# A change to a kernel

A Trainium2 kernel in raw Bass. Each change is traced through the code before it is run; then its result is given, and at the end why.

## The inputs

From the reference program:

~~~python
D_MODEL = 1024
BATCH = 1
SEQ = 512
DEPTH = 1
HEAD_DIM = 64
MIX_WIDTH = D_MODEL
ATTN_WIDTH = MIX_WIDTH // 2
FOURIER_WIDTH = MIX_WIDTH - ATTN_WIDTH
N_FOURIER_GROUPS = FOURIER_WIDTH // HEAD_DIM
N_Q_HEADS = ATTN_WIDTH // HEAD_DIM
Q_PER_KV = 4
N_KV_HEADS = N_Q_HEADS // Q_PER_KV
KV_WIDTH = N_KV_HEADS * HEAD_DIM
IN_PROJ_WIDTH = FOURIER_WIDTH + ATTN_WIDTH + 2 * KV_WIDTH
WINDOW = 128
BLOCK = 128
N_BUCKETS = 32
MAX_DISTANCE = 128
N_EXPERTS = 16
CAPACITY_FACTOR = 2
D_EXPERT = 1024
N_ADA = 6
EPS = 1e-6
DEPTH_2 = 2
BLOCK_Q = 128
NORM_EPS = 1e-6
MLA_HEADS = 8
MLA_Q_RANK = 256
MLA_KV_RANK = 128
MLA_NOPE = 64
MLA_ROPE = 32
MLA_V = 64
ROPE_BASE = 10000.0
DIFF_HEADS = 4
DIFF_QK = 64
DIFF_V = 2 * DIFF_QK
DIL_CONFIGS = ((128, 1), (512, 4), (2048, 16))
DIL_GROUPS = len(DIL_CONFIGS)
DIL_HEADS_PER_GROUP = 4
SB_HEADS = 4
D_FF = 2816
CONV_WIDTH = 3
EVEN_IN = sum(EVEN_SPLITS)
EVEN_OUT = MLA_HEADS * MLA_V + DIFF_HEADS * DIFF_V
SB_QKV = SB_HEADS * HEAD_DIM
def setup_inputs(seed=0):
    out = dict(first_inputs(seed))
    for name, value in second_inputs(seed + 1).items():
        if name != "x":
            out[name + "_2"] = value
    return out
def setup_inputs(seed=0):
    import zlib
    import numpy as np
    out = dict(_drawn_inputs(seed))
    spreads = {}
    factors = {'norm_mix_g': 8.0,
     'norm_ffn_g': 5.161,
     'b_fourier': 2.827,
     'q_norm_g': 8.0,
     'k_norm_g': 8.0,
     'sink': 8.0,
     'ev_cq_g_2': 6.716,
     'ev_ckv_g_2': 3.635,
     'ev_lam_k2_2': 34.176,
     'ffn_conv_b_2': 16.749,
     'ev_lam_q1_2': 8.0,
     'ev_lam_k1_2': 8.0,
     'ev_lam_q2_2': 5.296,
     'ev_subln_g_2': 8.0,
     'ev_post_g_2': 6.221,
     'od_pre_g_2': 5.303,
     'od_post_g_2': 6.708,
     'ffn_pre_g_2': 3.275,
     'ffn_post_g_2': 4.685}
    for name, (base, spread) in spreads.items():
        noise = np.random.default_rng([zlib.crc32(name.encode()), seed]).standard_normal(out[name].shape)
        drawn = base * np.exp(spread * noise) if base else spread * noise
        out[name] = __import__('jax').numpy.asarray(drawn.astype(out[name].dtype))
    for name, factor in factors.items():
        out[name] = (out[name] * factor).astype(out[name].dtype)
    return out
~~~

## The kernel

This version passes the check below. Parts that the changes do not touch are left out, as marked.

~~~python
import math
from contextlib import ExitStack
import numpy as np
import concourse.bass as bass
from concourse import mybir
F32 = mybir.dt.float32
F32R = mybir.dt.float32r
ALU = mybir.AluOpType
ACT = mybir.ActivationFunctionType
AX_X = mybir.AxisListType.X
P = 128
S = 512
TT = S // P
D = 1024
DT = D // P
HD = 64
EPS = 1e-6
NEG = -1e30
N_HEADS, KV_HEADS = 8, 2
# ... lines 20 to 35 left out
RING = 6
SLAB = 2048
# ... lines 38 to 48 left out
    at = {}
# ... lines 50 to 105 left out
    at, w = {}, 0
    for name, v in table.items():
        at[name] = (w, v.shape[1])
# ... lines 109 to 116 left out
def build(nc, t, out, CONST_AT):
    VEC = vec_columns()
    with ExitStack() as ctx:
# ... lines 120 to 122 left out
        def sem(name):
            if name not in sems:
                sems[name] = ctx.enter_context(nc.semaphore(name))
            return sems[name]
        def alias(name, shape, before=0, dtype=F32R):
            with ExitStack() as tmp:
                if before:
                    tmp.enter_context(nc.sbuf_tensor(f"{name}_before", [P, before], F32))
                return tmp.enter_context(nc.sbuf_tensor(name, shape, dtype))
# ... lines 132 to 135 left out
        xT = sb("xT", [P, DT, S])
        h_high = alias("h_high", [P, DT, S])
        hT = sb("hT", [P, DT, S])
        const = sb("const", [P, t["const"].shape[1]])
        vec = sb("vec", [P, len(VEC_GROUPS) * P])
        mod = sb("mod", [P, 48])
# ... lines 142 to 144 left out
        norm_area = alias("norm_area", [P, SLAB], dtype=F32)
        ff_split0 = alias("ff_split0", [P, 2, S])
        square = sb("square", [P, SQ, S])
        root = sb("root", [P, S])
        ff_split1 = alias("ff_split1", [P, 2, S])
        rstd = sb("rstd", [P, 2, S])
        normed = rstd
        WORK = 20000
        LOW_EV, LOW_OD, LOW_FF = 0, 2 * 6 * S + TT * 12 * HD + 4 * S + TT * SB_H * HD, (FT + 8) * S
        low_ev, low_od, low_ff = (alias(f"low_{n}", [P, DT, S], at) for n, at in (("ev", LOW_EV), ("od", LOW_OD), ("ff", LOW_FF)))
        MOE_AT = 7168 + 2 * DT * N_EXP + 3 * TT * N_EXP + N_EXP + TT + 8 + 3 * TT * P
# ... lines 156 to 161 stand in the diff
        bias_dram = nc.dram_tensor("bias_rows", (N_HEADS, BIAS_W), F32, kind="Internal").ap()
        def cst(name):
            a, w = CONST_AT[name]
# ... lines 165 to 167 left out
        assert CONST_AT["dil2"][0] + S == MASKS + SLAB
        ident, ones, head_ones = cst("ident"), cst("ones"), cst("head_ones")
        rel, causal = cst("rel"), cst("causal")
        ymix = hT
        def col(name, i=0):
            return vec[:, VEC[name] + i:VEC[name] + i + 1]
        class Area:
            def __init__(self, at=0):
                self.at = at
            def take(self, *shape):
                n = int(np.prod(shape))
                v = work[:, self.at:self.at + n]
                self.at += n
                assert self.at <= WORK, self.at
                if len(shape) == 1:
                    return v
                names = "abcd"[:len(shape)]
                return v.rearrange(f"p ({' '.join(names)}) -> p {' '.join(names)}",
                                   **{x: s for x, s in zip(names, shape)})
# ... lines 187 to 197 left out
        a = Area()
        x_tok = a.take(TT, D)
        vec_row = a.take(len(VEC_GROUPS), P)
        lam_b = a.take(4, HD)
# ... lines 202 to 207 stand in the diff
        k1 = a.take(S)
        v1 = a.take(TT, P)
        fold = a.take(2, 2, S)
        seq_dft = a.take(2, TT, SEQ_W)
        four_a = a.take(2, SEQ_W)
        chan_w = a.take(2, TT, P)
        bias1 = a.take(N_HEADS, 3 * P)
        wf = a.take(8 * HD)
        relb = a.take(N_HEADS)
        bias_row = a.take(BIAS_W)
        pt1 = a.take(2, 2, 3 * P)
        s_at = a.at
        bias_up = a.take(N_HEADS, 3 * P)
        s1 = Area(s_at).take(3, 2, 1 + 3 * P)
        a = Area()
        h_tok = a.take(TT, D)
        b = Area(a.at)
# ... lines 225 to 288 left out
        slabs = []
        MOE_N = 24 * PAIRS
        HIGH_SLOTS, TAIL_SLOTS, H_SLOTS = (RING, RING + 1), range(RING + 2, RING + 6), (RING + 6, RING + 7)
        CONST_SLOT, NORM_SLOT = RING + 8, RING + 9
        N_SLOTS = RING + 10
        EARLY = 6
        slot_loaded = [sem(f"slot{i}_loaded") for i in range(N_SLOTS)]
# ... lines 296 to 299 left out
        def slot_of(g):
            if g < EARLY:
                return (*TAIL_SLOTS, *HIGH_SLOTS)[g]
            if not moe_at or g < moe_at[0]:
                return (g - EARLY) % RING
            if g < moe_at[0] + MOE_N:
                return moe_slots[(g - moe_at[0]) % N_SLOTS]
            return late_slots[(g - moe_at[0] - MOE_N) % RING]
# ... lines 308 to 331 left out
        def viewed(words, shape):
            g = len(slabs)
            shape_of[g] = (words, shape)
            return shape(slab_view(g)[:, 0:words])
        def plan_cols(w, c0, n, used, count):
            kt = w.shape[0] // P
            v = viewed(kt * n, lambda x: x.rearrange("p (k n) -> p k n", k=kt))
            g = plan([(v, w[:, c0:c0 + n].rearrange("(k p) n -> p k n", p=P))], used, count)
            return g, v
        def plan_rows(w, k0, nk, used, count):
            n = w.shape[1]
            v = viewed(nk * n, lambda x: x.rearrange("p (k n) -> p k n", k=nk))
            g = plan([(v, w[k0 * P:(k0 + nk) * P, :].rearrange("(k p) n -> p k n", p=P))], used, count)
            return g, v
        def loaded(eng, g):
# ... lines 347 to 357 stand in the diff
            return len(split_slabs) - len(gvs)
        def high_of(n, words):
            return w_third[:, 0:words] if high_place[n] == 2 else w_high[:, high_place[n], 0:words]
        def halves(g):
            n = split_slabs.index(g)
            words, shape = shape_of[g]
            return shape(high_of(n, words)), shape(ring_low[:, slot_of(g), 0:words])
        def ready_pe(pe, g):
            if g in split_slabs:
                pe.wait_ge(sem("split_low"), split_slabs.index(g) + 1)
            else:
                loaded(pe, g)
        def split_act(act, n):
# ... lines 371 to 380 stand in the diff
            g = split_slabs[n]
            dve.wait_ge(sem("split_high"), n + 1)
            words = shape_of[g][0]
            dve.tensor_tensor(ring_low[:, slot_of(g), 0:words], slab_view(g)[:, 0:words], high_of(n, words).bitcast(F32),
                              ALU.subtract).then_inc(sem("split_low"), 1)
        w_ada = t["w_ada"][0]
        ada_w = []
        def plan_ada(c):
            for k in range(DT):
                v = slab_view(len(slabs))
                ada_w.append((plan([(v, w_ada[P * k:P * k + P, SLAB * c:SLAB * c + SLAB])], sem("ada_used"), len(ada_w) + 1), v))
        plan_ada(0)
        w_in = t["w_in"][0]
# ... lines 394 to 405 stand in the diff
            plan_ada(c)
        w_out = t["w_out"][0]
        out1_w = []
        for j in range(4):
            v = slab_view(len(slabs)).rearrange("p (k n) -> p k n", k=DT)
            cs = slice(256 * j, 256 * j + 256)
            pieces = [(v[:, 0:4, :], w_out[0:S, cs].rearrange("(k p) n -> p k n", p=P))]
            for b in range(2):
                r0 = S + 256 * b
                pieces.append((v[64 * b:64 * b + 64, 4:8, :],
                               w_out[r0:r0 + 256, cs].rearrange("(k p) n -> p k n", p=HD)))
            out1_w.append((plan(pieces, sem("out1_done"), 2 * (j + 1)), v))
        MOE_0 = len(slabs)
# ... lines 419 to 438 left out
        for m in range(MOE_N):
            v = slab_view(len(slabs)).rearrange("p (k n) -> p k n", k=2)
            moe_w.append((plan([(v, moe_source(m // 24, m % 24))], sem("moe_used"), m + 1), v))
        late_slots += sorted(range(RING), key=lambda n: slot_holds[n])
        high_free = [slot_holds[n] - MOE_0 + 1 for n in HIGH_SLOTS]
        ew = t["ev_w_in_2"][0]
        ev_cq = plan_cols(ew, 0, 256, sem("evin_done"), 2)
        ev_kv = plan_cols(ew, 256, 160, sem("evin_done"), 4)
        ev_dq = [plan_cols(ew, 416 + 256 * j, 256, sem("evin_done"), 4 + 2 * (j + 1)) for j in range(2)]
        ev_dk = [plan_cols(ew, 928 + 256 * j, 256, sem("evin_done"), 8 + 2 * (j + 1)) for j in range(2)]
        ev_dv = [plan_cols(ew, 1440 + 256 * j, 256, sem("evin_done"), 12 + TT * (j + 1)) for j in range(2)]
        ev_uq = plan_cols(t["ev_w_uq_2"][0], 0, 768, sem("mlaq_done"), MLA_H)
        ev_ukv = plan_cols(t["ev_w_ukv_2"][0], 0, 1024, sem("mlak_done"), MLA_H + TT)
        ev_out = [plan_cols(t["ev_w_out_2"][0], 256 * j, 256, sem("out2_done"), 2 * (j + 1)) for j in range(4)]
        def plan_ffn(i):
            up, down = [], []
            wu, wd = t["ffn_w_up_2"][i], t["ffn_w_down_2"][i]
            for j in range(FT):
# ... lines 457 to 459 left out
                up.append((plan(pieces, sem("up_done"), 2 * FT * i + 2 * (j + 1)), v))
            for j in range(FT // 2):
                down.append(plan_rows(wd, 2 * j, 2, sem("down_used"), FT * i + 2 * (j + 1)))
# ... lines 463 to 465 left out
        od_qk = [plan_cols(ow, 256 * j, 256, sem("odin_done"), 2 * (j + 1)) for j in range(6)]
        od_v = [plan_cols(ow, 1536 + 256 * j, 256, sem("odin_done"), 12 + TT * (j + 1)) for j in range(3)]
        od_sqk = [plan_cols(ow, 2304 + 256 * j, 256, sem("odin_done"), 24 + 2 * (j + 1)) for j in range(2)]
# ... lines 469 to 475 stand in the diff
        OD_SPLIT = split(OD_SLABS, third=2)
        UP_SPLIT[1], DOWN_SPLIT[1] = split(ffn_w[1][0], third=2), split(ffn_w[1][1])
        def half(v, i, n=HD):
            return v[n * (i % 2):n * (i % 2) + n]
        class Unit:
            def __init__(self, kind, segs, vals, out, pair, lead=0):
                self.kind, self.segs, self.vals, self.out, self.pair, self.lead = kind, segs, vals, out, pair, lead
                self.width = sum(w for _, w in segs)
# ... lines 484 to 522 left out
        class Attention:
# ... lines 524 to 541 left out
            def multiplied(self, u):
                return sem("att_pv"), self.first + u + 1
            def out(self, u):
# ... lines 545 to 547 left out
                return sem("att_out"), self.first - self.late0 + u + 1 - late
# ... lines 549 to 602 left out
        def attention_act(act, att):
            units, s = att.units, att.s
            n, u0 = len(units), att.first
            def exponents(u):
                act.wait_ge(sem("att_max"), u0 + u + 1)
                w = units[u].lead + units[u].width
                for r in range(2):
                    row = s[:, u % att.bufs, r, 0:w]
                    act.activation(row, row, ACT.Exp, bias=st_neg[:, u % 4, r:r + 1], accum_out=st_den[:, u % 4, r:r + 1])                       .then_inc(sem("att_exp"), 1)
            def turned(u):
                at = att.turned(u - 1)[1] if u else att.chunk0
                for c, (r, j0, m) in enumerate(units[u].chunks):
# ... lines 615 to 617 left out
                    act.activation(att.pt[u % 2][r][:, P * j0:P * (j0 + m)],
                                   bank[TURN_BANKS[(at + c - att.chunk0) % 2]][:, 0:P * m], ACT.Copy).then_inc(sem("att_pt"), 1)
            def out(u):
                o = bank[att.out_banks[u % len(att.out_banks)]]
                act.wait_ge(*att.multiplied(u))
                if units[u].kind == "late":
                    act.activation(spread_rec[:, u % 2, :], o[:, P:2 * P], ACT.Copy).then_inc(sem("att_spread"), 1)
                else:
                    act.activation(units[u].out, o[:, 0:P], ACT.Copy).then_inc(sem("att_out"), 1)
# ... lines 627 to 635 left out
        def attention_dve(dve, mark, att, before_unit=None):
# ... lines 637 to 640 left out
            for step in range(n + 3):
# ... lines 642 to 674 left out
                if 0 <= v < n and units[v].kind != "late":
# ... lines 676 to 678 left out
                    if x.kind == "minus":
# ... lines 680 to 682 left out
                        dve.scalar_tensor_tensor(p0, p1, rec[:, 1:2], p0, ALU.mult, ALU.add).then_inc(sem("att_probs"), 2)
# ... lines 684 to 692 left out
        BEFORE = {x[0]: tuple(sum(y[c] for y in NORMS[:i]) for c in range(1, 4)) for i, x in enumerate(NORMS)}
# ... lines 694 to 704 left out
        SUM_BANK, SPREAD_BANK = 6, 7
        def wide_step(name, what):
            (at,) = [e for e, steps in WIDE_STEPS.items() if what in steps[name]]
            steps = WIDE_STEPS[at]
            return sem(at), sum(len(steps[n]) for n in WIDE[:WIDE.index(name)]) + steps[name].index(what) + 1
# ... lines 710 to 712 left out
        def route_step(name):
            (at,) = [e for e, steps in ROUTE_STEPS.items() if name in steps]
            return sem(at), ROUTE_STEPS[at].index(name) + 1
        def scaled(name, n=1):
            return sem("norm_scaled"), BEFORE[name][2] + n
        X_TOKEN_BANK, OUT_TOKEN_BANK = ((7, 0), (1, 2)), ((3, 4), (5, 6))
        def added(name, k=DT):
            return sem("x_added"), DT * POST.index(name) + k
# ... lines 721 to 725 left out
        def rms_root(act, name, norms, n):
            act.wait_ge(sem("norm_summed"), BEFORE[name][0] + sum(len(x[0]) for x in norms[:n + 1]))
            if n >= 2:
                act.wait_ge(*scaled(name, n - 1))
            act.activation(rstd[:, n % 2, :], bank[6 + n % 2][:, :], ACT.Sqrt, scale=norms[n][2], bias=eps_col)\
               .then_inc(sem("norm_root"), 1)
        def rms_sum(pe, name, norms, n):
            s0, n0, _ = BEFORE[name]
            srcs, m, _ = norms[n]
# ... lines 735 to 748 left out
            e.then_inc(sem("norm_scaled"), 1)
        def wide_square(act, name, k, x):
            act.activation(squared(name, k), x, ACT.Square).then_inc(sem("wide_squared"), 1)
        def wide_part(act, name):
            act.wait_ge(*wide_step(name, "second"))
            act.activation(WIDE_PART, bank[SUM_BANK][:, :], ACT.Copy).then_inc(wide_step(name, "part")[0], 1)
        def wide_root(act, name):
            act.wait_ge(*wide_step(name, "sums"))
            act.activation(sqrt_col, bank[SUM_BANK][:, 0:TT], ACT.Sqrt, scale=1.0 / D, bias=eps_col)\
               .then_inc(wide_step(name, "root")[0], 1)
        def root_table(act):
            act.activation(idle_col, eps_col, ACT.Sqrt)
        def wide_keep(act, name):
            act.wait_ge(*wide_step(name, "spread"))
            act.activation(root[:, :], bank[SPREAD_BANK][:, :], ACT.Copy).then_inc(wide_step(name, "kept")[0], 1)
        def wide_sum(pe, name, ks):
            pe.wait_ge(sem("wide_squared"), DT * WIDE.index(name) + ks[-1] + 1)
# ... lines 766 to 769 left out
            mm.then_inc(wide_step(name, "first" if ks[0] == 0 else "second")[0], 1)
# ... lines 771 to 773 left out
        def token_sums(pe, name, last):
# ... lines 775 to 778 left out
            if last:
                pe.wait_ge(sem("wide_squared"), DT * WIDE.index(name) + DT)
# ... lines 781 to 784 left out
        def wide_inverse(dve, name):
            dve.wait_ge(*wide_step(name, "root"))
            dve.reciprocal(inverse_col, sqrt_col).then_inc(sem("wide_inverse"), 1)
        def inverted(name):
            return sem("wide_inverse"), WIDE.index(name) + 1
        def wide_spread(pe, name):
            pe.wait_ge(*inverted(name))
            for i in range(TT):
                mm = pe.matmul(bank[SPREAD_BANK][:, P * i:P * i + P], inverse_col[:, i:i + 1].to_broadcast([P, P]), ident, start=True,
                               stop=True)
            mm.then_inc(wide_step(name, "spread")[0], 1)
# ... lines 796 to 802 stand in the diff
            dve.wait_ge(*wide_step(name, "spread"))
            t0 = DT * POST.index(name)
            for k in range(DT + 1):
                if k < DT:
                    if k >= 2:
                        dve.wait_ge(*added(name, k - 1))
                    dve.scalar_tensor_tensor(normed[:, k % 2, :], src[:, k, :], gain(k), bank[SPREAD_BANK][:, :], ALU.mult, ALU.mult)\
# ... lines 810 to 814 left out
        def gained(name, k):
            return sem("x_gained"), DT * LATE.index(name) + k
        def gain_x_act(act, name, ready, gain, third, behind=0):
            root_table(act)
            for k in range(DT + behind):
                if k < DT:
                    act.wait_ge(*ready(k))
                    act.activation(h_high[:, k, :], xT[:, k, :], ACT.Copy, scale=gain(k)).then_inc(sem("x_gained"), 1)
# ... lines 823 to 835 left out
        def start_late_pe(pe, step, name, tiles, early, sums):
# ... lines 837 to 846 left out
            for k in range(DT):
                pe.wait_ge(*gained(name, k + 1))
                for i, (g, st, mv, m, w) in enumerate(tiles):
                    if k == 0:
                        pe.wait_ge(sem("split_high"), split_slabs.index(g) + 1)
# ... lines 852 to 857 left out
            for k in range(DT):
                pe.wait_ge(sem("x_low"), DT * LATE.index(name) + k + 1)
# ... lines 860 to 885 left out
        QK_AT = 2 * TT
        NORM_QK = [([x], head_ones, 1.0 / HD) for x in q1_tiles + [k1]]
        NORM_C = [([cq[:, 0, :], cq[:, 1, :]], ones, 1.0 / 256), ([ckv], ones, 1.0 / 128)]
        NORM_SUB = [([ymix[:, 4 + h, :]], ones, 1.0 / DIFF_V) for h in range(DIFF_H)]
        def project_pe(pe, name, banks, tiles, ready=None, within=None, after=None, started=0, skip=0):
            for i, (g, st, mv, m, w) in enumerate(tiles):
                if i < skip:
                    continue
                ready_pe(pe, g)
                if i >= len(banks):
                    pe.wait_ge(sem(f"{name}_copied"), i - len(banks) + 1)
                for kt in range(started if i < len(banks) else 0, len(st)):
                    if ready and i == 0:
                        pe.wait_ge(*ready(kt))
                    mm = pe.matmul(bank[banks[i % len(banks)]][0:m, 0:w], st[kt], mv[kt], start=(kt == 0),
                                   stop=(kt == len(st) - 1))
                    if within and i == len(tiles) - 1 and 2 * (kt + 1) == len(st):
                        within()
                mm.then_inc(sem(f"{name}_done"), 1)
                if after:
                    after(i)
        def start_pe(pe, banks, tiles, kts, after=None):
            for i, b in enumerate(banks):
                g, st, mv, m, w = tiles[i]
# ... lines 910 to 914 left out
        def features(gv, src, c0, n=P):
            g, v = gv
            kt = v.shape[1]
            return (g, [v[:, k, c0:c0 + n] for k in range(kt)], [src[:, k, :] for k in range(kt)], n, S)
        def tokens(gv, src, i, c0, n):
            g, v = gv
            kt = v.shape[1]
            return (g, [src[:, k, P * i:P * i + P] for k in range(kt)], [v[:, k, c0:c0 + n] for k in range(kt)], P, n)
        def three(w_hi, w_lo, x_hi, x_lo):
            return [(w_hi, x_hi), (w_lo, x_hi), (w_hi, x_lo)]
        def split_features(g, low, pick, kt=DT):
            hi, lo = halves(g)
            p = [x for k in range(kt) for x in three(pick(hi, k), pick(lo, k), h_high[:, k, :], low[:, k, :])]
            return (g, [x[0] for x in p], [x[1] for x in p], pick(hi, 0).shape[-1], S)
        def split_columns(gv, low, c0, n=P):
            return split_features(gv[0], low, lambda v, k: v[:, k, c0:c0 + n])
        def split_tokens(gv, low, i, c0, n):
            hi, lo = halves(gv[0])
            t = slice(P * i, P * i + P)
            p = [x for k in range(DT) for x in three(hi[:, k, c0:c0 + n], lo[:, k, c0:c0 + n], h_high[:, k, t], low[:, k, t])]
            return (gv[0], [x[1] for x in p], [x[0] for x in p], P, n)
        def copy_out(eng, name, i, nb, o, m, w, scale=1.0):
# ... lines 937 to 948 stand in the diff
        evin_out = ([(cq[:, 0, :], P, S), (cq[:, 1, :], P, S), (ckv, P, S), (kr[0:96], 96, S)]
                    + [(dq[:, h, :], P, S) for h in range(4)] + [(dk[:, h, :], P, S) for h in range(4)]
                    + [(dv[:, i, 256 * j:256 * j + 256], P, 256) for j in range(2) for i in range(TT)])
        odin_tiles = ([split_columns(gv, low_od, P * c) for gv in od_qk for c in range(2)]
                      + [split_tokens(gv, low_od, i, 0, 256) for gv in od_v for i in range(TT)]
                      + [split_columns(gv, low_od, P * c) for gv in od_sqk for c in range(2)]
                      + [split_tokens(od_sv, low_od, i, 0, 256) for i in range(TT)])
# ... lines 956 to 987 left out
        def sb_log_act(act, h):
# ... lines 989 to 997 left out
            act.activation(t, t, ACT.Ln, bias=1.0).then_inc(sem("sb_log"), 1)
# ... lines 999 to 1001 left out
        def sb_out_act(act, h):
            act.wait_ge(sem("sb_pv"), h + 1)
            act.activation(half(ymix, h)[:, 2 + h // 2, :], bank[4][0:HD, :], ACT.Copy).then_inc(sem("sb_out"), 1)
# ... lines 1005 to 1035 left out
        def ff_high_act(act, i, k):
# ... lines 1037 to 1039 left out
            act.activation(ff_half(k)[0], ff[:, k, :], ACT.Copy).then_inc(sem("ff_high"), 1)
        def ff_low_dve(dve, i, k):
            dve.wait_ge(sem("ff_high"), FT * i + k + 1)
            dve.tensor_tensor(ff_half(k)[1], ff[:, k, :], ff_half(k)[0].bitcast(F32), ALU.subtract).then_inc(sem("ff_low"), 1)
# ... lines 1044 to 1056 left out
        def _(sp):
            sp.dma_start(const[:, 0:FIRST], t["const"][:, 0:FIRST]).then_inc(sem("const_loaded"), 16)
            def load(g):
                pieces, _, _ = slabs[g]
                if before_in_slot[g] is not None:
                    _, used, count = slabs[before_in_slot[g]]
                    sp.wait_ge(used, count)
                for o, i in pieces:
                    sp.dma_start(o, i).then_inc(slot_loaded[slot_of(g)], 16)
            sp.dma_start(x_tok, t["x"][0].rearrange("(i p) d -> p i d", p=P)).then_inc(sem("x_loaded"), 16)
            for g in range(0, DT + 2):
                load(g)
            for c0, c1 in ((FIRST, MASKS), (MASKS + SLAB, t["const"].shape[1])):
                sp.dma_start(const[:, c0:c1], t["const"][:, c0:c1]).then_inc(sem("tables_loaded"), 16)
# ... lines 1071 to 1076 stand in the diff
                    sp.wait_ge(sem("out1_done"), DT)
                if before_in_slot[g] is None and slot_of(g) == NORM_SLOT:
                    sp.wait_ge(*wide_step("ffn", "sums"))
                load(g)
            for g in range(MOE_0 + MOE_N, len(slabs)):
                load(g)
                if g == MOE_0 + MOE_N + RING - 1:
                    sp.wait_ge(sem("moe_used"), slot_holds[CONST_SLOT] - MOE_0 + 1)
                    sp.dma_start(const[:, MASKS:MASKS + SLAB], t["const"][:, MASKS:MASKS + SLAB]).then_inc(sem("tables_loaded"), 16)
            for i in range(TT):
                for j in range(2):
                    sp.wait_ge(sem("y_ready"), 2 * i + j + 1)
                    sp.dma_start(out[0][P * i:P * i + P, S * j:S * j + S], x_tok[:, i, S * j:S * j + S]).then_inc(sem("y_stored"), 16)
            sp.wait_ge(sem("y_stored"), 16 * 2 * TT)
        @block.gpsimd
        def _(pool):
# ... lines 1093 to 1096 left out
            pool.dma_start(sink_b, t["sink"].to_broadcast([P, N_HEADS])).then_inc(sem("gain_loaded"), 16)
            for i, name in enumerate(("ev_lam_q1_2", "ev_lam_k1_2", "ev_lam_q2_2", "ev_lam_k2_2")):
                pool.dma_start(lam_b[:, i, :], t[name].to_broadcast([P, HD])).then_inc(sem("lam_loaded"), 16)
            pool.wait_ge(sem("ada_used"), len(TAIL_SLOTS))
# ... lines 1101 to 1104 left out
                .then_inc(sem("wf_loaded"), 16)
# ... lines 1106 to 1115 left out
        def _(pe):
            pe.wait_ge(sem("const_loaded"), 16)
            def turn_vec(g):
                n = sum(x[1] for x in VEC_GROUPS[g])
                pe.transpose(bank[1 + g][:, 0:n], vec_row[0:n, g, :], ident[0:n, 0:n]).then_inc(sem("vec_turned"), 1)
# ... lines 1121 to 1134 left out
            def ada_slab(m):
# ... lines 1136 to 1141 left out
                mm.then_inc(sem("ada_used"), 1)
            def ada_turn(part):
                pe.wait_ge(sem("ada_row"), 2 * (part + 1))
                for q in range(TT):
                    mm = pe.transpose(bank[ADA_BANK[part]][:, P * q:P * q + 98], mod_row[0:98, part, P * q:P * q + P],
                                      ident[0:98, 0:98])
                mm.then_inc(sem("ada_turned"), 1)
            for m in range(DT):
# ... lines 1150 to 1152 left out
                if m == 1:
                    pe.wait_ge(sem("late_vec_loaded"), 16 * sum(len(g) for g in VEC_GROUPS[1:]))
                    pe.wait_ge(sem("x_copied"), DT)
                    for g in range(1, len(VEC_GROUPS)):
# ... lines 1157 to 1163 stand in the diff
                    pe.matmul(bank[5][0:N_HEADS, :], relb[0:N_BUCKETS + 1, :], cst("bucket")[0:N_BUCKETS + 1, :], start=True,
# ... lines 1165 to 1171 stand in the diff
                    pe.wait_ge(sem("bias_copied"), h - 1)
                pe.matmul(bank[4 + h % 2][:, 0:3 * P], cst("flip"), bias_up[:, h, :], start=True, stop=True)\
                  .then_inc(sem("bias_flipped"), 1)
            pe.wait_ge(sem("bias_copied"), N_HEADS)
            pe.wait_ge(sem("wf_loaded"), 16)
            pe.wait_ge(sem("in1_copied"), len(in1_tiles))
# ... lines 1178 to 1184 left out
            for f in range(TT):
                for odd in range(2):
                    i = 2 * f + odd
                    if i >= 4:
                        pe.wait_ge(sem("dft_copied"), i - 3)
                    for k in range(2):
                        mm = pe.matmul(bank[i % 4][:, 0:2 * DFT_W], fold[:, odd, k, P * f:P * f + P], v[:, k, odd], start=(k == 0),
# ... lines 1192 to 1197 stand in the diff
                    pe.wait_ge(sem("dft_copied"), 4 * f + 6 if f == 0 else 2 * TT)
                if f >= 2:
                    pe.wait_ge(sem("four_copied"), f - 1)
                for c in range(2):
                    mm = pe.matmul(bank[2 * (f % 2) + c][:, 0:SEQ_W], chan_w[:, c, f, :], seq_dft[:, c, f, :], start=True, stop=True)
# ... lines 1203 to 1208 stand in the diff
                pe.wait_ge(sem("out1_copied"), k + 1)
                if k >= 2:
                    pe.wait_ge(sem("htok_copied"), k - 1)
                for i in range(TT):
                    mm = pe.transpose(bank[4 + k % 2][:, P * i:P * i + P], xT[:, k, P * i:P * i + P], ident)
# ... lines 1214 to 1291 left out
            def gate_up_pe(i, e, w):
# ... lines 1293 to 1301 left out
                mm.then_inc(sem("moe_used"), 1)
# ... lines 1303 to 1307 left out
            def down_pe(i, e, w):
# ... lines 1309 to 1315 left out
                mm.then_inc(sem("moe_used"), 1)
# ... lines 1317 to 1400 left out
            project_pe(pe, "out2", [0, 1, 2, 3], out2_tiles, started=4, ready=lambda k: scaled("sub", k - 3),
                       within=lambda: wide_sum(pe, "evpost", range(4, 7)),
                       after=lambda i: wide_sum(pe, "evpost", range(4)) if i == 4 else None)
# ... lines 1404 to 1469 left out
            project_pe(pe, "out3", [0, 1, 2, 3], out3_tiles, started=2, within=lambda: wide_sum(pe, "odpost", range(4, 7)),
                       after=lambda i: wide_sum(pe, "odpost", range(4)) if i == 4 else None)
# ... lines 1472 to 1483 left out
            for i in range(2):
                turn_tokens(xT, i, X_TOKEN_BANK[i]).then_inc(sem("x_last_turned"), 1)
            token_sums(pe, "fpost1", True)
            pe.wait_ge(sem("down_copied"), 2 * DT)
            for i in range(TT):
                if i == 1:
                    pe.wait_ge(*wide_step("fpost1", "root"))
# ... lines 1491 to 1493 left out
                if i + 2 < TT:
                    pe.wait_ge(sem("x_last_copied"), 2 * (i + 1))
                    turn_tokens(xT, i + 2, X_TOKEN_BANK[i]).then_inc(sem("x_last_turned"), 1)
        @block.scalar
        def _(act):
# ... lines 1499 to 1504 left out
            def copy_vec(g):
                n = sum(x[1] for x in VEC_GROUPS[g])
                act.wait_ge(sem("vec_turned"), g + 1)
                act.activation(vec[:, P * g:P * g + n], bank[1 + g][:, 0:n], ACT.Copy).then_inc(sem("vec_copied"), 1)
# ... lines 1509 to 1517 left out
            def ada_rows(part):
                if part:
                    act.wait_ge(sem("pool_cleared"), 3)
                act.wait_ge(sem("ada_used"), 3 * DT if part else DT)
                for j in range(2):
                    rows = slice(32 * j, 32 * j + 1 + part)
                    r = act.activation(mod_row[rows, part, :], bank[ADA_BANK[part]][rows, :], ACT.Copy)
                r.then_inc(sem("ada_row"), 1)
# ... lines 1526 to 1540 stand in the diff
                    act.dma_start(bias_dram, bias_row[0:N_HEADS]).then_inc(sem("bias_stored"), 16)
# ... lines 1542 to 1549 stand in the diff
            act.wait_ge(sem("pool_cleared"), 1)
            act.wait_ge(sem("chan_done"), 1)
            for c in range(2):
                w = bank[4 + c][0:HD, :].rearrange("p (f b d) -> p f b d", b=2, d=HD)
                for b in range(2):
                    act.activation(chan_w[HD * b:HD * b + HD, c, :, HD * b:HD * b + HD], w[:, :, b, :], ACT.Copy)\
                       .then_inc(sem("chan_copied"), 1)
            for i in range(2 * TT):
                f, odd = divmod(i, 2)
# ... lines 1559 to 1564 stand in the diff
                    act.wait_ge(sem("four_copied"), f - 1)
                act.activation(four_a[:, f % 2, :], bank[2 * (f % 2)][:, 0:SEQ_W], ACT.Identity, bias=col("b_fourier", f))\
                   .then_inc(sem("four_even"), 1)
            attention_act(act, WIN_A)
            ada_rows(1)
            def copy_h(k):
                act.wait_ge(sem("htok_turned"), k + 1)
                act.activation(h_tok[:, :, P * k:P * k + P], bank[4 + k % 2][:, :].rearrange("p (i d) -> p i d", i=TT), ACT.Copy)\
# ... lines 1573 to 1579 left out
            act.activation(shift_row, bank[7][:, 0:N_EXP], ACT.Copy).then_inc(route_step("shift_copied")[0], 1)
# ... lines 1581 to 1594 left out
            act.activation(aff_T[0:N_EXP, :], bank[5][0:N_EXP, :], ACT.Copy).then_inc(route_step("affT_copied")[0], 1)
            def rows_act(i, j):
                act.wait_ge(sem("gathered"), 2 * i + j + 1)
                act.activation(x_rows[:, S * j:S * j + S], bank[GATHER_BANK[j]][:, :], ACT.Copy).then_inc(sem("xrow_copied"), 1)
            def gathered_act(i, j):
                act.wait_ge(sem("x_turned_e"), 2 * i + j + 1)
                for k in range(4 * j, 4 * j + 4):
                    act.activation(x_in[:, k, :], bank[X_BANK[j]][:, P * (k % 4):P * (k % 4) + P], ACT.Identity,
                                   scale=gain2[:, k:k + 1], bias=mod[:, 24 + k:25 + k]).then_inc(sem("xin_copied"), 1)
            def pick_act(i):
                act.wait_ge(sem("pick_turned"), i + 1)
                act.activation(pick[:, :], bank[6][:, :], ACT.Copy).then_inc(sem("pick_copied"), 1)
            def silu_expert_act(i, e):
                act.wait_ge(sem("moe_used"), i * (2 * E_SLABS) + 8 * (e + 1))
# ... lines 1609 to 1613 left out
            def y_act(i, e):
                act.wait_ge(sem("moe_used"), i * (2 * E_SLABS) + 16 + 4 * (e + 1))
# ... lines 1616 to 1650 left out
            for h in range(MLA_H):
                act.wait_ge(sem("mlaq_done"), h + 1)
                act.activation(q_mla[0:96, h, :], bank[h % 2][0:96, :], ACT.Copy).then_inc(sem("mlaq_copied"), 1)
            for h in range(MLA_H):
                act.wait_ge(sem("mlak_done"), h + 1)
                act.activation(k_mla[0:NOPE, h, :], bank[h % 4][0:NOPE, :], ACT.Copy).then_inc(sem("mlak_copied"), 1)
            for i in range(TT):
                act.wait_ge(sem("mlak_done"), MLA_H + i + 1)
                act.activation(v_mla[:, i, :], bank[(MLA_H + i) % 4][:, :], ACT.Copy).then_inc(sem("mlak_copied"), 1)
# ... lines 1660 to 1727 left out
        def _(dve):
# ... lines 1729 to 1739 left out
            for k in range(DT):
                dve.wait_ge(sem("x_turned"), k + 1)
                dve.tensor_copy(xT[:, k, :], bank[2 + k % 4][:, :]).then_inc(sem("x_copied"), 1)
# ... lines 1743 to 1745 left out
            def ada_rows_dve(part):
# ... lines 1747 to 1750 left out
                dve.wait_ge(sem("ada_used"), 3 * DT if part else DT)
# ... lines 1752 to 1755 left out
            def ada_columns(part):
                dve.wait_ge(sem("ada_turned"), part + 1)
                turned = bank[ADA_BANK[part]][:, :].rearrange("p (q j r) -> p j q r", q=TT, j=TT)
                for c in ((0,), (1, 2))[part]:
                    link(dve.tensor_tensor(mod_v[:, c], turned[:, :, :, c - part], b_v[:, c], ALU.add))
            def ada_gain(o, scale, g):
                link(dve.scalar_tensor_tensor(o[:, :], mod[:, scale:scale + DT], 1.0, vec[:, VEC[g]:VEC[g] + DT], ALU.add, ALU.mult))
            wide_inverse(dve, "mix")
            dve.wait_ge(*inverted("mix"))
            ada_rows_dve(0)
            dve.wait_ge(sem("vec_copied"), 1)
# ... lines 1767 to 1772 stand in the diff
            dve.wait_ge(sem("lam_exp"), 1)
            link(dve.tensor_tensor(lam_t[:, 4:5], lam_t[:, 3:4], lam_t[:, 2:3], ALU.subtract))
# ... lines 1775 to 1786 stand in the diff
                b = bank[2 * (f % 2) + 1]
                dve.tensor_tensor(ymix[:, f, 0:HALF + 1], four_a[:, f % 2, 0:HALF + 1], b[:, 0:HALF + 1], ALU.add)
                dve.tensor_tensor(ymix[:, f, S - 1:HALF:-1], four_a[:, f % 2, 1:HALF], b[:, 1:HALF], ALU.subtract)\
                   .then_inc(sem("four_copied"), 1)
            dve.wait_ge(sem("bias_copied"), N_HEADS)
# ... lines 1792 to 1794 left out
            for k in range(DT):
                dve.wait_ge(sem("out1_done"), k + 1)
                dve.scalar_tensor_tensor(xT[:, k, :], bank[k % 4][:, :], mod[:, 16 + k:17 + k], xT[:, k, :], ALU.mult,
                                         ALU.add).then_inc(sem("out1_copied"), 1)
# ... lines 1799 to 1829 left out
            dve.tensor_scalar(rank[0:N_EXP, :], rank[0:N_EXP, :], -1.0, None, ALU.add).then_inc(route_step("rank_ready")[0], 1)
# ... lines 1831 to 1856 left out
            def scattered_dve(i, k, banks):
                dve.wait_ge(sem("scatter_done"), i * DT + (k + 1))
                dve.scalar_tensor_tensor(xT[:, k, :], bank[banks[k % len(banks)]][:, :], mod[:, 40 + k:41 + k], xT[:, k, :],
                                         ALU.mult, ALU.add).then_inc(sem("scattered"), 1)
# ... lines 1861 to 1903 left out
            for h in range(MLA_H):
# ... lines 1905 to 1907 left out
                dve.tensor_tensor(q_mla[R, h, :], tmp_a[R, :], tmp_b[R, :], ALU.add).then_inc(sem("mlaq_roped"), 1)
# ... lines 1909 to 1928 left out
            def ffn_dve(i):
# ... lines 1930 to 1933 left out
                for j in range(FT):
# ... lines 1935 to 1945 left out
                    for b in range(2):
# ... lines 1947 to 1953 left out
                        dve.scalar_tensor_tensor(y[:, 2:S], u[:, 0:S - 2], vec[:, cw + f:cw + f + 1], y[:, 2:S],
                                                 ALU.mult, ALU.add).then_inc(sem("up_conv"), 1)
# ... lines 1956 to 1960 left out
                for n, m in enumerate(DOWN_ORDER):
                    gain = 1.0 if i == 0 else col("ffn_post_g_2", DT + m)
                    dve.wait_ge(sem("wide_squared"), DT * WIDE.index(f"fpost{i}") + n + 1)
                    dve.tensor_scalar(out_ff[:, m, :], bank[m][:, :], gain, None, ALU.mult).then_inc(sem("down_copied"), 1)
# ... lines 1965 to 2034 left out
~~~

## The check

Each version is built for the chip and then run in the instruction-level simulator with its race detector on. The run must end, and the outputs must be finite and agree with the reference within bounds. A version can fail by a data race, a semaphore race, a deadlock, NaN or inf, wrong values, a read of memory that it has not written, or a refusal by the build. The simulator fills memory that was never written with NaN and refuses most reads of bytes that still belong to an earlier tile.

## Change 1, to the kernel above

~~~diff
--- before.py
+++ after.py
@@ -156,6 +156,8 @@
         pick = alias("pick", [P, S], MOE_AT)
         y_high, y_low = (alias(f"y_{n}", [P, D], MOE_AT + S + at) for n, at in (("high", 0), ("low", D)))
         MOE_END = MOE_AT + S + 2 * D
+        IN_AT = WORK - 4 * SLAB
+        low_in = alias("low_in", [P, DT, S], IN_AT)
         w_third = alias("w_third", [P, SLAB], 4 * SLAB)
         work = sb("work", [P, WORK])
         bank = [ctx.enter_context(nc.psum_tensor(f"bank{i}", [P, S], F32)) for i in range(8)]
@@ -202,6 +204,7 @@
         lam_p = a.take(2, HD)
         mod_row = a.take(ADA_C, S)
         ADA_BANK = [0, 6]
+        h_in = Area(IN_AT).take(DT, S)
         a = Area()
         u_tok = a.take(TT, S)
         q1 = a.take(TT, S)
@@ -347,11 +350,14 @@
             eng.wait_ge(slot_loaded[slot_of(g)], loaded_at[g])
         split_slabs = []
         high_place, high_before, high_holder = [], [], {}
-        def split(gvs, third=None):
+        def split(gvs, third=None, first=None):
             for i, (g, _) in enumerate(gvs):
                 n = len(split_slabs)
-                place = 2 if i == third else n % 2
-                high_before.append(high_holder.get(place))
+                place = 2 if i == third else i % 2
+                if first and i < 2:
+                    high_before.append(first[i])
+                else:
+                    high_before.append(slabs[high_holder[place]][1:] if place in high_holder else None)
                 high_holder[place] = g
                 high_place.append(place)
                 split_slabs.append(g)
@@ -371,10 +377,7 @@
             g = split_slabs[n]
             loaded(act, g)
             if high_before[n] is not None:
-                _, used, count = slabs[high_before[n]]
-                act.wait_ge(used, count)
-            elif n < 2:
-                act.wait_ge(sem("moe_used"), high_free[n])
+                act.wait_ge(*high_before[n])
             words = shape_of[g][0]
             act.activation(high_of(n, words), slab_view(g)[:, 0:words], ACT.Copy).then_inc(sem("split_high"), 1)
         def split_dve(dve, n):
@@ -394,12 +397,13 @@
         in_u = [plan_cols(w_in, 256 * j, 256, sem("in1_done"), TT * (j + 1)) for j in range(2)]
         in_q = []
         for j in range(2):
+            viewed(SLAB, lambda x: x.rearrange("p (k r n) -> p k r n", k=DT, r=2))
             v = slab_view(len(slabs)).rearrange("p (k r b c) -> p k r b c", k=DT, r=2, b=2)
             pieces = [(v[:, :, r, b, :], w_in[:, S + 256 * b + 128 * j + HD * r:S + 256 * b + 128 * j + HD * r + HD]
                        .rearrange("(k p) n -> p k n", p=P)) for r in range(2) for b in range(2)]
             in_q.append((plan(pieces, sem("in1_done"), 2 * TT + 2 * (j + 1)),
                          v.rearrange("p k r b c -> p k r (b c)")))
-        in_kv = plan_cols(w_in, 1024, 256, sem("in1_done"), 2 * TT + 4 + 1 + TT)
+        in_kv = plan_cols(w_in, 1024, 256, sem("in1_done"), 2 * TT + 4 + 2)
         v = slab_view(len(slabs))[:, 0:8 * DFT_W].rearrange("p (k o c n) -> p k o c n", k=2, o=2, c=2)
         dft_w = (plan([(v, t["dft"].rearrange("(k p) o c n -> p k o c n", p=P))], sem("dft_done"), 2 * TT), v)
         for c in range(1, ADA_C):
@@ -469,7 +473,8 @@
         od_sv = plan_cols(ow, 2816, 256, sem("odin_done"), 28 + TT)
         od_out = [plan_cols(t["od_w_out_2"][0], 512 * j, 512, sem("out3_done"), 4 * (j + 1)) for j in range(2)]
         ffn_w.append(plan_ffn(1))
-        EV_SPLIT = split([ev_cq, ev_kv] + ev_dq + ev_dk + ev_dv, third=2)
+        IN_SPLIT = split(in_u + in_q + [in_kv], first=[(sem("ada_used"), EARLY - 1 + i) for i in range(2)])
+        EV_SPLIT = split([ev_cq, ev_kv] + ev_dq + ev_dk + ev_dv, third=2, first=[(sem("moe_used"), n) for n in high_free])
         UP_SPLIT, DOWN_SPLIT = [0, 0], [0, 0]
         UP_SPLIT[0], DOWN_SPLIT[0] = split(ffn_w[0][0], third=2), split(ffn_w[0][1])
         OD_SLABS = od_qk + od_v + od_sqk + [od_sv]
@@ -796,7 +801,7 @@
         def wide_scale(dve, name, gain):
             dve.wait_ge(*wide_step(name, "spread"))
             for k in range(DT):
-                dve.scalar_tensor_tensor(hT[:, k, :], xT[:, k, :], gain(k), bank[SPREAD_BANK][:, :], ALU.mult, ALU.mult)\
+                dve.scalar_tensor_tensor(h_in[:, k, :], xT[:, k, :], gain(k), bank[SPREAD_BANK][:, :], ALU.mult, ALU.mult)\
                    .then_inc(sem("norm_scaled"), 1)
         def add_normed_dve(dve, name, src, gain):
             wide_inverse(dve, name)
@@ -937,12 +942,11 @@
             eng.wait_ge(sem(f"{name}_done"), i + 1)
             src = bank[i % nb][0:m, 0:w]
             eng.activation(o, src, ACT.Copy, scale=scale).then_inc(sem(f"{name}_copied"), 1)
-        in1_tiles = ([tokens(in_u[j], hT, i, 0, 256) for j in range(2) for i in range(TT)]
-                     + [(g, [v[:, k, r, :] for k in range(DT)], [hT[:, k, :] for k in range(DT)], P, S)
-                        for g, v in in_q for r in range(2)]
-                     + [features(in_kv, hT, 0)] + [tokens(in_kv, hT, i, P, P) for i in range(TT)])
+        in1_tiles = ([split_tokens(in_u[j], low_in, i, 0, 256) for j in range(2) for i in range(TT)]
+                     + [split_features(g, low_in, lambda v, k, r=r: v[:, k, r, :]) for g, _ in in_q for r in range(2)]
+                     + [split_columns(in_kv, low_in, 0), split_columns(in_kv, low_in, P)])
         in1_out = ([(u_tok[:, i, 256 * j:256 * j + 256], P, 256) for j in range(2) for i in range(TT)]
-                   + [(q1[:, i, :], P, S) for i in range(4)] + [(k1, P, S)] + [(v1[:, i, :], P, P) for i in range(TT)])
+                   + [(q1[:, i, :], P, S) for i in range(4)] + [(k1, P, S), (root[:, :], P, S)])
         evin_tiles = ([split_columns(ev_cq, low_ev, 0), split_columns(ev_cq, low_ev, P), split_columns(ev_kv, low_ev, 0), split_columns(ev_kv, low_ev, 64, 96)]
                       + [split_columns(gv, low_ev, P * c) for gv in ev_dq + ev_dk for c in range(2)]
                       + [split_tokens(gv, low_ev, i, 0, 256) for gv in ev_dv for i in range(TT)])
@@ -1071,6 +1075,8 @@
             for g in range(DT + 2, MOE_0):
                 load(g)
             for g in range(MOE_0, MOE_0 + MOE_N):
+                if g - MOE_0 < N_SLOTS and slot_of(g) in HIGH_SLOTS:
+                    sp.wait_ge(sem("in1_done"), len(in1_tiles))
                 if g - MOE_0 < N_SLOTS and slot_of(g) == TAIL_SLOTS[0]:
                     sp.wait_ge(*WIN_A.out(len(win_units) - 1))
                 if before_in_slot[g] is None and slot_of(g) == H_SLOTS[0]:
@@ -1157,7 +1163,7 @@
                         turn_vec(g)
             ada_turn(0)
             def in1_after(i):
-                if i == 1:
+                if i == 4:
                     pe.wait_ge(sem("tables_loaded"), 32)
                     pe.wait_ge(sem("relb_loaded"), 16)
                     pe.wait_ge(sem("pool_cleared"), 2)
@@ -1165,7 +1171,24 @@
                               stop=True).then_inc(sem("bias_sum"), 1)
                 if QK_AT < i <= QK_AT + len(NORM_QK):
                     rms_sum(pe, "qk", NORM_QK, i - QK_AT - 1)
-            project_pe(pe, "in1", [0, 1, 2, 3], in1_tiles, ready=lambda k: (sem("h1_ready"), k + 1), after=in1_after)
+            begun = in1_tiles[0:4]
+            for k in range(DT):
+                pe.wait_ge(sem("h1_ready"), k + 1)
+                if k == 0:
+                    pe.wait_ge(sem("split_high"), IN_SPLIT + 1)
+                for i, (_, st, mv, m, w) in enumerate(begun):
+                    pe.matmul(bank[i][0:m, 0:w], st[3 * k], mv[3 * k], start=(k == 0), stop=False)
+            pe.wait_ge(sem("split_low"), IN_SPLIT + 1)
+            for k in range(DT):
+                for i, (_, st, mv, m, w) in enumerate(begun):
+                    pe.matmul(bank[i][0:m, 0:w], st[3 * k + 1], mv[3 * k + 1], start=False, stop=False)
+            for k in range(DT):
+                pe.wait_ge(sem("h1_low"), k + 1)
+                for i, (_, st, mv, m, w) in enumerate(begun):
+                    mm = pe.matmul(bank[i][0:m, 0:w], st[3 * k + 2], mv[3 * k + 2], start=False, stop=(k == DT - 1))
+                    if k == DT - 1:
+                        mm.then_inc(sem("in1_done"), 1)
+            project_pe(pe, "in1", [0, 1, 2, 3], in1_tiles, after=in1_after, skip=4)
             pe.wait_ge(sem("bias_loaded"), 16 * N_HEADS)
             for h in range(N_HEADS):
                 if h >= 2:
@@ -1192,6 +1215,9 @@
                                        stop=(k == 1))
                     mm.then_inc(sem("dft_done"), 1)
             pe.wait_ge(sem("chan_copied"), 4)
+            for i in range(TT):
+                mm = pe.transpose(bank[4][:, P * i:P * i + P], root[:, P * i:P * i + P], ident)
+            mm.then_inc(sem("v_turned"), 1)
             for f in range(TT):
                 pe.wait_ge(sem("dft_copied"), 2 * (f + 1))
                 if f < 2:
@@ -1203,6 +1229,7 @@
                 mm.then_inc(sem("four_done"), 1)
             pe.wait_ge(sem("four_copied"), TT)
             pe.wait_ge(*scaled("qk", 5))
+            pe.wait_ge(sem("v_turned"), 2)
             attention_pe(pe, WIN_A, lambda u: ada_slab(DT + u))
             pe.wait_ge(*WIN_A.out(len(win_units) - 1))
             def turn_x(k):
@@ -1526,15 +1553,19 @@
             for g in range(1, len(VEC_GROUPS)):
                 copy_vec(g)
             ada_rows(0)
+            split_act(act, IN_SPLIT)
             for k in range(DT):
                 act.wait_ge(*scaled("mix", k + 1))
-                act.activation(hT[:, k, :], hT[:, k, :], ACT.Identity, bias=mod[:, k:k + 1]).then_inc(sem("h1_ready"), 1)
+                act.activation(h_high[:, k, :], h_in[:, k, :], ACT.Identity, bias=mod[:, k:k + 1]).then_inc(sem("h1_ready"), 1)
             act.wait_ge(sem("lam_dots"), 1)
             act.activation(lam_t[:, 2:4], lam_t[:, 0:2], ACT.Exp).then_inc(sem("lam_exp"), 1)
+            split_act(act, IN_SPLIT + 1)
             act.wait_ge(sem("lam_used"), 1)
             for i, (o, m, w) in enumerate(in1_out):
                 copy_out(act, "in1", i, 4, o, m, w)
-                if i == 1:
+                if i in (3, 7, 9):
+                    split_act(act, IN_SPLIT + (3, 7, 9).index(i) + 2)
+                if i == 4:
                     act.wait_ge(sem("bias_sum"), 1)
                     act.activation(bias_row[0:N_HEADS, :], bank[5][0:N_HEADS, :], ACT.Copy).then_inc(sem("bias_row"), 1)
                     act.wait_ge(sem("bias_row"), 1)
@@ -1542,8 +1573,9 @@
                 if QK_AT <= i < QK_AT + len(NORM_QK):
                     act.wait_ge(sem("in1_copied"), i + 1)
                     rms_square(act, "qk", NORM_QK, i - QK_AT, 0)
-                if QK_AT + 2 <= i < QK_AT + 2 + len(NORM_QK):
+                if QK_AT + 2 <= i:
                     rms_root(act, "qk", NORM_QK, i - QK_AT - 2)
+            rms_root(act, "qk", NORM_QK, len(NORM_QK) - 1)
             for h in range(N_HEADS):
                 act.wait_ge(sem("bias_flipped"), h + 1)
                 act.activation(bias1[:, h, :], bank[4 + h % 2][:, 0:3 * P], ACT.Copy).then_inc(sem("bias_copied"), 1)
@@ -1559,6 +1591,8 @@
                 act.wait_ge(sem("dft_done"), i + 1)
                 act.activation(seq_dft[:, :, f, odd:HALF + 2:2], bank[i % 4][:, 0:2 * DFT_W].rearrange("p (c n) -> p c n", c=2),
                                ACT.Copy).then_inc(sem("dft_copied"), 1)
+            act.wait_ge(sem("v_turned"), 1)
+            act.activation(v1[:, :, :].rearrange("p i n -> p (i n)"), bank[4][:, :], ACT.Copy).then_inc(sem("v_turned"), 1)
             for f in range(TT):
                 act.wait_ge(sem("four_done"), f + 1)
                 if f >= 2:
@@ -1767,6 +1801,12 @@
             ada_columns(0)
             ada_gain(gain1, DT, "norm_mix_g")
             wide_scale(dve, "mix", lambda k: gain1[:, k:k + 1])
+            split_dve(dve, IN_SPLIT)
+            for k in range(DT):
+                dve.wait_ge(sem("h1_ready"), k + 1)
+                dve.scalar_tensor_tensor(low_in[:, k, :], h_in[:, k, :], mod[:, k:k + 1], h_high[:, k, :].bitcast(F32), ALU.add,
+                                         ALU.subtract).then_inc(sem("h1_low"), 1)
+            split_dve(dve, IN_SPLIT + 1)
             dve.wait_ge(sem("lam_loaded"), 64)
             link(dve.tensor_tensor(lam_p, lam_b[:, 0::2, :], lam_b[:, 1::2, :], ALU.mult))
             dve.reduce_sum(lam_t[:, 0:2], lam_p, AX_X).then_inc(sem("lam_dots"), 1)
@@ -1775,12 +1815,15 @@
             dve.tensor_scalar(neg_lam, lam_t[:, 4:5], -LAM_INIT, None, ALU.add).then_inc(sem("lam_used"), 1)
             dve.wait_ge(sem("gain_loaded"), 96)
             link(dve.tensor_scalar(subln_g, subln_g, 1.0 - LAM_INIT, None, ALU.mult))
+            split_dve(dve, IN_SPLIT + 2)
             for k in range(2):
                 dve.wait_ge(sem("in1_copied"), 2 * TT)
                 dve.tensor_tensor(fold[:, 0, k, :], u_tok[:, k, :], u_tok[:, k + 2, :], ALU.add)
                 dve.tensor_tensor(fold[:, 1, k, :], u_tok[:, k, :], u_tok[:, k + 2, :], ALU.subtract).then_inc(sem("folded"), 1)
             for n in range(5):
                 x = (q1_tiles + [k1])[n]
+                if n < 2:
+                    split_dve(dve, IN_SPLIT + 3 + n)
                 rms_dve(dve, "qk", n, [(x, x, qg_col if n < 4 else kg_col)])
             for f in range(TT):
                 dve.wait_ge(sem("four_even"), f + 1)
~~~

### Trace

1. Hunks in order.
 - Layout: `IN_AT = WORK - 4 * SLAB`, and alias `low_in` [P, DT, S] there. `h_in` is a view of `work` at the same offset.
 - `split`/`split_act`: place is now `i % 2`, and the wait pairs come from `first` or the earlier holder.
 - Plan: `viewed` for `in_q`; the `in_kv` count becomes 2*TT+4+2 = 14. `IN_SPLIT` covers five slabs.
 - `wide_scale` writes `h_in` instead of `hT`.
 - `in1_tiles`: 14 split tiles; the v tile goes to `root`.
 - SP: high slots for the MoE wait on `in1_done` 14.
 - PE: the bias matmul moves from i == 1 to i == 4; a hand-begun group covers banks 0..3; transposes of `root` go to bank 4; new semaphore `v_turned`.
 - ACT: `h_high` from `h_in`, five splits, the `bias_row` copy at i == 4, roots, and a `v1` copy.
 - DVE: `low_in` writes with `h1_low`, and five `split_dve` calls.

2. Semaphores of the split first. Slabs: u0 (tiles 0-3), u1 (4-7), q0 (8, 9), q1 (10, 11), kv (12, 13). Could the ACT splits block on themselves? The first two wait `ada_used` 5 and 6, the users of the early slabs 4 and 5 placed in HIGH_SLOTS by `(*TAIL_SLOTS, *HIGH_SLOTS)[g]`. The third, at i = 3, waits `in1_done` 4, which copy 3 already needed. The fourth, at i = 7, waits 8, and the fifth, at i = 9, waits 10. Each is met by `eng.wait_ge(sem(f"{name}_done"), i + 1)` in the copy just before it.

3. Could DVE and PE block each other? Tile 10 needs `split_low` of q1, issued at n = 0 before `rms_dve` 0. That `rms_dve` needs ACT's root 0 at i = 10, after tile 10. Tile 12 needs kv's low half, issued at n = 1 after `rms_dve` 0, which does not need tile 12. Root 4 follows the loop, and sum 4 is issued after tile 13. No cycle shows. `v_turned` goes PE 1, ACT waits 1 and adds 1, PE waits 2: one order only.

4. The hand-begun group: each of banks 0..3 holds one accumulation group, with `start=(k == 0)` on its first matmul only and `stop` at the last of the third pass. The st/mv lists step by 3 per k, matching `three`. `project_pe(..., skip=4)` then continues with tile 4 after `in1_copied` 1. Four bank groups, four increments, total 14 with the ten others. The counts agree.

5. `low_in` over `h_in`: DVE reads `h_in[:, k]` plus the bias minus `h_high` and writes the same elements in place. ACT's read of `h_in[:, k]` precedes it through `h1_ready` k+1. Equal offsets element by element, so this overlay by itself closes.

6. What else lies under those words? IN_AT = 20000 - 8192 = 11808; length 8*512 = 4096, so words 11808..15904 of `work`. This is the lower half of a 4*SLAB tail. The second Area must be added up.
 - `u_tok` 0..2048, `q1` ..4096, `k1` ..4608, `v1` ..5120, `fold` (2*2*512) ..7168.
 - `seq_dft` is 8*SEQ_W. Line `seq_dft[:, :, f, odd:HALF + 2:2]` writes HALF+2 columns, and the `ymix` slice `S - 1:HALF:-1` against `1:HALF` gives HALF = 256, so SEQ_W is at least 258. With 258: ..9232, `four_a` ..9748.
 - `chan_w` 1024 ..10772, `bias1` 8*384 ..13844, `wf` 512 ..14356, `relb` 8 ..14364, `bias_row` 512 (its copy takes a whole bank row of 512) ..14876, `pt1` 1536 ..16412, `bias_up` 3072 ..19484, within WORK.

 The definition of SEQ_W is left out. Could a larger one move `bias_row` clear? Each extra column adds 10 words, and `bias_up` ending within 20000 limits the addition to 516 words. `bias_row` then starts no later than 14880, still below 15904. The overlap is certain.

7. Is `bias_row` live while `low_in` is? ACT at i == 4 runs `act.activation(bias_row[0:N_HEADS, :], bank[5][0:N_HEADS, :], ACT.Copy)` after `bias_sum` 1. With SEQ_W 258 those are partitions 0..7, words 14364..14876: the end of `low_in` k = 4 (13856..14368) and nearly all of k = 5 (14368..14880). PE still needs `low_in` for tiles 5..13: `split_tokens` and `split_features` take `low[:, k, ...]` for every k over all 128 partitions.

8. Does anything order the two? The bias matmul is issued by `in1_after` after tile 4 and increments `bias_sum`. PE then goes straight on to tile 5, whose only waits are `ready_pe` for u1 (already met) and `in1_copied` 2. Neither waits for the `bias_row` write. ACT's wait on `bias_sum` says nothing of tiles 5..13. So PE reads of `low_in[:, 5, :]` and ACT's write there are unordered. The Trainium skill's architecture page says the engines run in parallel and synchronize only through semaphores.

9. `relb` and `wf`: `relb` at 14356..14364 lies inside `low_in`/`h_in` k = 4, and `wf` at 13844..14356 in k = 3 and 4. `wide_scale` writes `h_in[:, 4, :]`, and `low_in[:, 4, :]` follows. The PE reads `relb[0:N_BUCKETS + 1, :]` after tile 4. If `relb` was loaded earlier, DVE overwrote it; if later, it spoils `low_in` before tiles 5..13. The pool's lines for `relb` are partly left out, so the exact instant is not visible, but no instant works: its load must precede the bias matmul, and `low_in` is needed on both sides of that. The `wf` DMA is guarded by `pool.wait_ge(sem("ada_used"), len(TAIL_SLOTS))` ahead of it; any further guard in the missing lines is unknown.

10. Correction on scope of step 5: the in-place overlay is safe only between `h_in` and `low_in`. Overlay with the second Area is not. `bias1` (10772..13844) also overlaps k = 0..3, but its copies wait `bias_flipped`, issued after all of in1, so that one closes for the in1 reads. `pt1` is used in attention, later still.

11. Remaining places. The `v1` path: `root` is written by copy 13, PE transposes it into bank 4 after its `in1_copied` 14 wait, and ACT copies out after `v_turned` 1. Bank 4's previous readers, the chan copies, are covered by `chan_copied` 4 just ahead. The SP wait on `in1_done` 14 keeps the high slots until the split weights are consumed. Operand types follow the split pattern used elsewhere (`bitcast(F32)` on the high half for DVE). No refusal shows.

12. Weighing. Deadlock and semaphore order close in steps 2 and 3. The fault met on every schedule is memory reuse: `low_in` lies over `relb` and `bias_row`, which are used in the middle of in1, with no wait between PE's reads of `low_in` and ACT's write of `bias_row`. Wrong values would follow too, but the race detector sees the unordered accesses first. Forecast: a data race in `work`.

Verdict before the run: it fails with a data race (chance of passing: 4 in 100).

### Result

The version failed with a data race.

~~~text
RaceCondition: Single-core race (core 0)
WRITE(work) without proper synchronization with prior op WRITE(work) that updates wf_loaded to 16, but this WRITE only waited on wf_loaded >= 0. The prior op is SDMA packets on SWDGE queue 0 (qPoolDynamic) engines 0,1,2,3,4,5,6,7,8,9,10,11,12,13,14,15 (#10 on engine 0).
Prior Instruction I-778 :  PL DMACopy out=[dt.float32@work_set+13844:[[20000, 64], [64, 8], [1, 64]]] in=[dt.float32@in_w_fourier_set:[[64, 64], [4096, 8], [1, 64]]] queue=qPoolDynamic mode=Copy oob_is_err=True cce_op=AluOpType.bypass single_packet=False ant_dge_precooked=False  update:S[wf_loaded]+=16
Current Instruction I-12159 : DVE TensorScalarPtr out=[dt.float32@work_set+13344:[[20000, 128], [1, 512]]] in=[dt.float32@xT_set+1536:[[4096, 128], [1, 512]], dt.float32@gain1_set+3:[[8, 128], [1, 1]], dt.float32@bank7_set:[[512, 128], [1, 512]]] op0=AluOpType.mult reverse0=False op1=AluOpType.mult reverse1=False apply_transpose=False is_tensor_scalar_addr=False is_scalar_tensor_tensor=True is_tensor_tensor_scan=False negate_second_output=False  update:S[norm_scaled]++1
~~~

## Trying a fix

Steps 6 and 9: I-778 fills `wf` at 13844, while I-12159 writes `h_in` k = 3 at 13344..13856. `bias1` must move behind `bias_row`, leaving `wf`, `relb`, `bias_row` below 11808. Separately, step 3 missed a cycle: `lam_dots` follows DVE's second split, ACT's second split follows `lam_dots`.

~~~diff
--- before.py
+++ after.py
@@ -215,8 +215,8 @@
         four_a = a.take(2, SEQ_W)
         chan_w = a.take(2, TT, P)
-        bias1 = a.take(N_HEADS, 3 * P)
         wf = a.take(8 * HD)
         relb = a.take(N_HEADS)
         bias_row = a.take(BIAS_W)
+        bias1 = a.take(N_HEADS, 3 * P)
         pt1 = a.take(2, 2, 3 * P)
         s_at = a.at
@@ -1558,7 +1558,7 @@
                 act.wait_ge(*scaled("mix", k + 1))
                 act.activation(h_high[:, k, :], h_in[:, k, :], ACT.Identity, bias=mod[:, k:k + 1]).then_inc(sem("h1_ready"), 1)
+            split_act(act, IN_SPLIT + 1)
             act.wait_ge(sem("lam_dots"), 1)
             act.activation(lam_t[:, 2:4], lam_t[:, 0:2], ACT.Exp).then_inc(sem("lam_exp"), 1)
-            split_act(act, IN_SPLIT + 1)
             act.wait_ge(sem("lam_used"), 1)
             for i, (o, m, w) in enumerate(in1_out):
~~~

With `BIAS_W` likely 512, the three small tiles end at 11804, below `IN_AT` 11808. Of the second Area, `low_in` then overlaps only `bias1` (11804..14876) and `pt1`, both written after the in1 matmuls; the area total is unchanged. ACT's second split now needs only `ada_used` 6 and its slab, so DVE reaches `lam_dots` and the cycle opens. Remaining risks are left-out clears of `pt1` and the changed `i % 2` places in later splits. Passing is likelier than not. Chance of passing: 77 in 100.

The patched version deadlocked.

~~~text
DeadlockException: Deadlock detected!
simulate(): machine quiescent with 26 timeline(s) still parked — deadlock:
  core 0 I-11420: parked on SemWait { wait: SyncWait { sync_type: semaphore, id: 126, ant_name: Some("down_used"), wait_mode: sem_ge_imm, wait_value: Some(22), wait_reg: None }, receive_overhead_ns: 8 }
  core 0 I-11421: parked on DeviceAcquire { device: Engine { engine: Activation, component: WAIT_STAGE }, role: OTHER, parts: DeviceParts { mask: 65535, mode: 0 } }
  core 0 I-11423: parked on DeviceAcquire { device: Engine { engine: Activation, component: WAIT_STAGE }, role: OTHER, parts: DeviceParts { mask: 65535, mode: 0 } }
  core 0 I-11425: parked on DeviceAcquire { device: Engine { engine: Activation, component: WAIT_STAGE }, role: OTHER, parts: DeviceParts { mask: 65535, mode: 0 } }
[cut]
~~~

### A second try, on top of the first

The run got past both earlier faults; a third, which they hid, now shows. I-11420 parks, with Activation instructions queued behind it, on `down_used` 22, which is 2 * (10 + 1): the last of FT // 2 = 11 down slabs of layer 0. Before the change, `n % 2` ran on across groups: EV 8, up 22, down 11, so that slab stood at n = 40, place 0, and the first OD slab at n = 41, place 1, waiting for 20. The change's `i % 2` restarts OD at place 0, so ACT waits for 22 at its first OD split. Likely that split precedes ACT work the last down matmuls need. A repair must restore the alternation: after five IN slabs, later groups need `(n + 1) % 2`; IN and EV, which pass `first`, keep `i % 2`. The message is cut.

~~~diff
--- before.py
+++ after.py
@@ -354,5 +354,5 @@
             for i, (g, _) in enumerate(gvs):
                 n = len(split_slabs)
-                place = 2 if i == third else i % 2
+                place = 2 if i == third else (i if first else n + 1) % 2
                 if first and i < 2:
                     high_before.append(first[i])
~~~

IN starts at n = 0 and EV at n = 5, both alternating from place 0. Up 0 then starts at place 0, down 0 at 0, OD at 1 and up 1 at 1, the places of the version before the change, with the same holders and counts. The first OD split therefore waits for `down_used` 20 again. The risk left is a fault later than the parked wait, or the values themselves; the rest of those phases is unchanged. Chance of passing: 88 in 100.

The patched version passed the check.

The run confirms that the moved `bias1`, the reordered split and the restored places pass together; the patched version was not run on a chip. The last two runs differ by the new `place` line alone, so that line cures the deadlock at OD; it adds no wait and gives up nothing of the split. What ACT still owed the last down matmuls stands in left-out lines, a guess marked "Likely". The `n + 1` holds only while IN has an odd number of slabs, so that line would need mending with the plan.

## Why change 1 failed

Two unordered writes to the same words race; the message itself says so. `wf_loaded` is waited for by PE after in1 and by nothing ahead of `wide_scale`. Before the change the scaled rows went to `hT`, apart from `work`, so `wf` could land during in1.

Even with the `lam_dots` cycle out of the way, a chip could be harmed: `wf` is read only after in1, so unless its DMA lands after the last in1 read, either its words are overwritten or those of `h_in` or `low_in` are. The DMA reaching SBUF does not wait for DVE.

The two deadlocks share a rule: an engine that waits in order must not wait for work which needs its own later instructions. The first is read from the printed lines, and no run reported it: the race stopped the failing version, and the first try mended both at once. For the second, that the work stands later on ACT is inferred. Before the change in1 had no splits beside `lam_dots`, and `n % 2` gave each group's first slab the place that the group before had not used last. Restarting the count by group lost that protection at OD, after the odd run of down slabs.

The trace in hindsight. The overlay was the right root, but the pair ranked first was not the one reported. Step 6 decided it; the message confirms its `wf` start of 13844, hence SEQ_W 258.

Step 3, "No cycle shows", is false: ACT waits for `lam_dots` before the second split, while DVE waits for that split's `split_high` before issuing `lam_dots`. Step 1 names the move to `i % 2`, but step 2 follows it through the five IN slabs alone; the later groups, where the second run stopped, were not traced. Step 12's claim that deadlock closes in steps 2 and 3 is therefore false for both deadlocks.

Step 8's "(already met)" supposes that tile 4 has run, which takes the same wait. With the first cycle u1 never gets `split_low`, so tiles 4 and 5, and the `bias_row` write, are never reached in the failing version. So step 12's "The fault met on every schedule" is false of the `bias_row` write; the reported pair is the `wf` DMA against `wide_scale`. Its "Wrong values would follow too" fails as well, since with that cycle the run could not end and give values.

Step 9 had `wf` over k = 3 and 4 but left it open on unseen Pool lines; the result settles it. The patched version has neither the overlay fault nor either cycle.

To carry over. When a new alias is laid over a hand-packed work area, add up each neighbour's words and check that its accesses to the shared words, DMA loads included, do not fall within the alias's lifetime and are ordered against it by waits or explicit drains. When splits are interleaved on two engines, write both engines' waits in program order. When a rule that assigns buffer places changes, recompute the places and waits of every group that uses it, at each boundary between groups.
